# Two-layer trunk: gated linear attention, gMLP, gated feed-forward, final norm

A Trainium2 kernel in raw Bass, and a series of changes to it. Each change is traced through the code, then its result is given.

The kernel runs a two-layer trunk on hand-synchronised engine queues: gated linear attention in 128-token chunks, a feed-forward layer, a gMLP layer, a second feed-forward layer and a final norm. The printed loops and slices give eight token tiles, eight contraction tiles, eight chunks and seven decay levels. Weights and activations are split into float32r high and low parts, ScalarE making the high parts and Pool or VectorE the low ones, and `product` sums three matmuls into one of the eight banks of `ps`. SP loads weights into rings and moves scratch and output tiles. Every reuse of a buffer or bank is ordered by counting semaphores, waits of an engine on its own semaphore included.

## The inputs

The reference program's inputs, by name, type and shape:

~~~text
x: float32 [1, 1024, 1024]
norm_mix: float32 [2, 1024]
norm_ffn: float32 [2, 1024]
norm_final: float32 [1024]
w_ffn_gate: float32 [2, 1024, 2816]
w_ffn_up: float32 [2, 1024, 2816]
w_ffn_down: float32 [2, 2816, 1024]
a_w_in: float32 [1, 1024, 3088]
a_w_gate2: float32 [1, 16, 512]
a_b_gate: float32 [1, 512]
a_g_norm: float32 [1, 256]
a_w_out: float32 [1, 1024, 1024]
b_w_in: float32 [1, 1024, 6144]
b_b_in: float32 [1, 6144]
b_ln_g: float32 [1, 3072]
b_ln_b: float32 [1, 3072]
b_w_s: float32 [1, 8, 128, 128]
b_b_s: float32 [1, 8, 128]
b_w_out: float32 [1, 3072, 1024]
c_w_pw1: float32 [0, 1024, 2048]
c_b_pw1: float32 [0, 2048]
c_w_dw: float32 [0, 31, 1024]
c_b_dw: float32 [0, 1024]
c_ln_g: float32 [0, 1024]
c_ln_b: float32 [0, 1024]
c_w_pw2: float32 [0, 1024, 1024]
c_b_pw2: float32 [0, 1024]
d_w_in: float32 [0, 1024, 2608]
d_pe_k: float32 [0, 32, 64]
d_w_ck1: float32 [0, 2048, 256]
d_w_ck2: float32 [0, 256, 64]
d_pe_v: float32 [0, 32, 64]
d_w_cv1: float32 [0, 2048, 256]
d_w_cv2: float32 [0, 256, 64]
d_w_out: float32 [0, 1024, 1024]
~~~

## The kernel

This version passes the check below. Parts that the changes do not touch are left out, as marked.

~~~python
from contextlib import ExitStack
import numpy as np
import concourse.bass as bass
from concourse import mybir
F32 = mybir.dt.float32
FR = mybir.dt.float32r
U8 = mybir.dt.uint8
ALU = mybir.AluOpType
ACT = mybir.ActivationFunctionType
P = 128
EPS = 1e-6
BANK = 512
GLA_HEADS = 4
GLA_TAU = 16.0
STAGES = 4
LEVELS = [64, 32, 16, 8, 4, 2, 1]
class WeightBlocks:
    def __init__(self, phases):
        self.phase, self.slot, self.landed, self.before = {}, [], [], []
        value, last = [0] * STAGES, [0] * STAGES
        for name, iterations, dmas, slots in phases:
            self.phase[name] = (len(self.slot), len(dmas))
# ... lines 23 to 38 left out
def trunk_kernel(nc, x, norm_mix, norm_ffn, norm_final, w_ffn_gate, w_ffn_up, w_ffn_down,
# ... lines 40 to 42 left out
    _, S, D = x.shape
    F = w_ffn_gate.shape[2]
    KT = D // P
    TT = S // P
    HALVES = S // BANK
    H = GLA_HEADS
    DK, DV = D // (2 * H), D // H
    RANK = a_w_gate2.shape[1]
    o_k, o_v, o_g, o_a = H * DK, 2 * H * DK, 2 * H * DK + H * DV, 2 * H * DK + 2 * H * DV
    CH = P
    E = b_w_out.shape[1]
    G = b_w_s.shape[1]
    GC = E // G
    GE = GC // P
    FC = 256
    FT = FC // P
    FSTEPS = F // FC
# ... lines 60 to 62 left out
    qk_d = nc.dram_tensor("qk_scratch", (2 * H, P, S), F32).ap()
    v_d = nc.dram_tensor("v_scratch", (S, D), F32).ap()
    al_d = nc.dram_tensor("a_lr_scratch", (RANK, S), F32).ap()
    u_d = nc.dram_tensor("gmlp_v_scratch", (G, TT, P, GC), F32).ap()
# ... lines 67 to 73 left out
    with ExitStack() as top:
        def make(stack, name, shape, dt=F32):
            return stack.enter_context(nc.sbuf_tensor(name, shape, dt))
        def sb(name, shape, dt=F32):
            return make(top, name, shape, dt)
        def sem(name):
            return top.enter_context(nc.semaphore(name))
        ps = top.enter_context(nc.psum_tensor("ps", [P, 8, BANK], F32))
        RING = 6144
# ... lines 83 to 94 left out
        def ga(name, shape, dt=F32):
            return make(gla, name, shape, dt)
# ... lines 97 to 196 left out
        def wait(eng, s, value):
            if not isinstance(value, int) or value > 0:
                eng.wait_ge(s, value)
        def ring(main, more, at, n):
            return main[:, at:at + n] if at < RING else more[:, at - RING:at - RING + n]
        def w_hi(at, n):
            return ring(w_hi_main, w_hi_more, at, n)
        def w_lo(at, n):
            return ring(w_lo_main, w_lo_more, at, n)
        def f32(ap):
            return ap.bitcast(F32)
        def k4(ap):
            return ap.rearrange("p (k t) -> p k t", k=4)
        def tile(t):
            return slice(t * P, (t + 1) * P)
        def half(h):
            return slice(h * BANK, (h + 1) * BANK)
        def of(i, per, k):
            return i * per + k
        def at_gla(m, k):
            return (m % 2) * 8 * BANK + k * BANK
        def at_ffn(b):
            return b * BANK
        def at_gv(b):
            return b * GC
        def at_gp(b):
            return b * GC if b < 8 else 8 * GC + (b - 8) * BANK
# ... lines 224 to 234 left out
        def src_gv(i, b):
            g = i * 2 + b // 8
            return [(0, GC, b_w_in[0, (b % 8) * P:(b % 8 + 1) * P, bass.ds(g * GC + E, GC)])]
# ... lines 238 to 267 left out
        def cut_hi(act, name, i, b, used):
            slot, landed, _, _ = blocks.at(name, i, b)
            at, n = place(name, b)
            wait(act, staged[slot], landed)
            if used is not None:
                wait(act, used[0], used[1])
            nc.scalar.activation(w_hi(at, n), stage[:, slot, 0:n], ACT.Copy).then_inc(w_hi_done, 1)
# ... lines 275 to 280 left out
        def block_cut(pe, name, i, b):
            wait(pe, w_lo_done, blocks.at(name, i, b)[2])
        def product(pe, bank, s_hi, s_lo, m_hi_, m_lo_, k, last):
            pe.matmul(bank, s_hi, m_hi_, start=(k == 0), stop=False)
            pe.matmul(bank, s_hi, m_lo_, start=False, stop=False)
            return pe.matmul(bank, s_lo, m_hi_, start=False, stop=last)
        def norm_square(act, n, t, source, slot):
            nc.scalar.activation(slot, source, ACT.Square,
                                 accum_out=stats[:, n, 0, t:t + 1]).then_inc(squared[n], 1)
            act.wait_ge(squared[n], t + 1)
            nc.scalar.activation(stats[:, n, 1, t:t + 1], stats[:, n, 0, t:t + 1], ACT.Sqrt,
                                 bias=eps_col[:, 0:1], scale=1.0 / D).then_inc(rooted[n], 1)
        def norm_apply(dve, n, t, source, slot):
            dve.wait_ge(rooted[n], t + 1)
            nc.vector.reciprocal(stats[:, n, 2, t:t + 1], stats[:, n, 1, t:t + 1]).then_inc(inverted[n], 1)
            dve.wait_ge(inverted[n], t + 1)
            dve.wait_ge(gain_ld, 16 * (n + 1))
            nc.vector.scalar_tensor_tensor(out=slot, in0=source, scalar=stats[:, n, 2, t:t + 1], in1=gain_bc[:, :],
                                           op0=ALU.mult, op1=ALU.mult).then_inc(normed[n], 1)
        def turn_bank(t, b):
            return 2 * b + (0 if t in (0, 2, 4) else 1)
        def norm_turn(pe, n, t, slot):
            pe.wait_ge(normed[n], t + 1)
            wait(pe, x_lo_done[n], 2 * (t - 1 if t < 6 else t))
            for k in range(KT):
                mm = pe.transpose(ps[:, turn_bank(t, k // 4), tile(k % 4)], slot[:, tile(k)], ident[:, :])
                if k % 4 == 3:
                    mm.then_inc(turned[n], 1)
        def norm_hi(act, n, t):
            for b in range(2):
                act.wait_ge(turned[n], 2 * t + b + 1)
                nc.scalar.activation(x_hi[:, 4 * b:4 * b + 4, tile(t)], k4(ps[:, turn_bank(t, b), :]),
                                     ACT.Copy).then_inc(x_hi_done[n], 1)
        def norm_lo(dve, n, t):
            for b in range(2):
                dve.wait_ge(x_hi_done[n], 2 * t + b + 1)
                nc.vector.tensor_tensor(x_lo[:, 4 * b:4 * b + 4, tile(t)], k4(ps[:, turn_bank(t, b), :]),
                                        f32(x_hi[:, 4 * b:4 * b + 4, tile(t)]),
                                        ALU.subtract).then_inc(x_lo_done[n], 1)
        def x_slot(t):
            return (x_in if t % 4 < 2 else x_more)[:, t % 2, :]
        vn_flat = vn[:, :, :].rearrange("p t c -> p (t c)")
        def out_slot(t):
            s = t % 5
            return work[:, s, :] if s < 2 else vn_flat[:, (s - 2) * D:(s - 1) * D]
        def level(ap, b):
            return ap.rearrange("p (m two b) -> p m two b", two=2, b=b)
        qk_flat = qk[:, :, :].rearrange("p h t -> p (h t)")
        q_all, k_all = qk_flat[:, 0:H * CH], qk_flat[:, H * CH:2 * H * CH]
        NL = len(LEVELS)
        NC = S // CH
        vb, vg, v_bias = vn[:, 0:2, :], vn[:, 2:6, :], vn[:, 6:8, :]
        def loop(eng, n, body):
            body(0, False)
            with eng.Fori(1, n - 1) as i:
                body(i, False)
            body(n - 1, True)
        block = top.enter_context(nc.Block())
        @block.sync
        def _(sp):
            def load_x(t):
                wait(sp, normed[0], t - 3)
                sp.dma_start(x_slot(t), x_d[t]).then_inc(x_ld[t % 4], 16)
            load_x(0)
            sp.dma_start(gain_bc[:, :], norm_mix[0].partition_broadcast(P)).then_inc(gain_ld, 16)
# ... lines 346 to 365 left out
            def chunk_loads(col, which):
# ... lines 367 to 369 left out
                elif which == "xc":
                    sp.dma_start(f32(xc_hi[:, :, :]), f32(x_hi[:, :, cols])).then_inc(xc_ld, 16)
                    sp.dma_start(f32(xc_lo[:, :, :]), f32(x_lo[:, :, cols])).then_inc(xc_ld, 16)
                elif which == "qk":
# ... lines 374 to 376 left out
            for m in range(4):
# ... lines 378 to 380 left out
                if m == 3:
                    sp.wait_ge(turned[0], 2 * TT)
                    sp.wait_ge(x_lo_done[0], 2 * TT)
                    sp.wait_ge(al_stored, 16)
                    chunk_loads(0, "al")
                    chunk_loads(0, "xc")
                for j in range(8):
# ... lines 388 to 394 left out
                    else:
                        sp.wait_ge(v_copied, 8 * (m // 2) + j + 1)
                        dst = v_d[tile(j), half(m // 2)]
                    sp.dma_start(dst, evac[:, q % 4, :]).then_inc(evac_stored[q % 4], 16)
                    if q == 25:
                        for s in range(4):
                            sp.wait_ge(evac_stored[s], 16 * 6)
                        chunk_loads(0, "qk")
            for s in range(4):
                sp.wait_ge(evac_stored[s], 16 * 8)
            chunk_loads(0, "v")
            for b in range(8):
                load_block(sp, "gla", 0, 40 + b)
            def at(value):
                return value if isinstance(value, int) else sp.snap(value)
            def move_y(c, col):
                sp.wait_ge(y_lo_done, of(c, 2, 2))
                cols = bass.ds(col, CH)
                sp.dma_start(f32(x_hi[:, :, cols]), f32(y_hi[:, :, :])).then_inc(y_moved, 16)
                sp.dma_start(f32(x_lo[:, :, cols]), f32(y_lo[:, :, :])).then_inc(y_moved, 16)
            def chunk(c, last):
                before, after = at((c - 1) * CH), at((c + 1) * CH)
                if not isinstance(c, int) or c > 0:
                    move_y(c - 1, before)
                if not last:
                    sp.wait_ge(g_ready, of(c, 2, 2))
                    if not isinstance(c, int) or c < NC - 2:
                        chunk_loads((c + 2) * CH, "al")
                    chunk_loads(after, "xc")
                    sp.wait_ge(qk_decayed, of(c, 2, 2))
                    sp.wait_ge(z_done, of(c, NL, NL))
                    sp.wait_ge(level_ready, of(c, NL + 1, 1))
                    chunk_loads(after, "qk")
                    sp.wait_ge(s_ready, of(c, 2, 2))
                    chunk_loads(after, "v")
            def residual(t):
                sp.dma_start(resid[:, t, :], x_d[t]).then_inc(xr_ld[t // 3 > 0], 16)
            sp.wait_ge(z_ready, 1)
            chunk_loads(CH, "al")
# ... lines 434 to 438 left out
            for b in range(48, 52):
                load_block(sp, "gla", 0, b)
            sp.wait_ge(g_ready, 2 * NC)
            residual(0)
            residual(1)
            sp.wait_ge(qk_decayed, 2 * NC - 1)
            sp.wait_ge(z_done, NL * NC)
            sp.wait_ge(level_ready, (NL + 1) * (NC - 1) + 1)
            residual(2)
            for b in range(52, 56):
                load_block(sp, "gla", 0, b)
            sp.wait_ge(o_ready, 2 * NC)
            for t in range(3, TT):
                residual(t)
# ... lines 453 to 461 left out
            def ffn_loads(layer):
                name = f"ffn{layer}"
                def step(i, last):
                    for b in range(8, 12):
                        load_block(sp, name, i, b)
                    if not last:
                        for b in range(8):
                            load_block(sp, name, i + 1, b)
                loop(sp, FSTEPS, step)
# ... lines 471 to 500 left out
            def group_loads(g):
                small_loads(g)
                v_loads(g)
# ... lines 504 to 535 left out
                else:
                    for b in range(8):
                        load_block(sp, "ffn1", 0, b)
            loop(sp, G, gp)
            sp.wait_ge(normed[3], TT)
            sp.dma_start(gain_bc[:, :], norm_final.partition_broadcast(P)).then_inc(gain_ld, 16)
            ffn_loads(1)
            for t in range(TT):
                sp.wait_ge(normed[4], t + 1)
                sp.dma_start(out_d[t], out_slot(t)).then_inc(out_stored[t % 5], 16)
            for s in range(5):
                sp.wait_ge(out_stored[s], 16 * ((TT - 1 - s) // 5 + 1))
        @block.gpsimd
        def _(pool):
            nc.gpsimd.memset(ones[:, :], 1.0).then_inc(consts_set, 1)
            nc.gpsimd.memset(eps_col[:, :], EPS).then_inc(consts_set, 1)
            for b in range(8):
                cut_lo(pool, "gla", 0, b)
            pool.wait_ge(wa_hi_done, 1)
            nc.gpsimd.tensor_tensor(wa_lo[:, :, :], wa_stage[:, :, :], f32(wa_hi[:, :, :]),
                                    ALU.subtract).then_inc(wa_lo_done, 1)
            for b in range(8, 40):
                cut_lo(pool, "gla", 0, b)
            def chunk(c, last):
                pool.wait_ge(bcum_done, c + 1)
                for n, b in enumerate(LEVELS):
                    bv, ev = level(bcum[:, :], b), level(ebuf[:, n % 2, :], b)
                    edge = bv[:, :, 0, b - 1:b].to_broadcast([P, H * CH // (2 * b), b])
                    wait(pool, z_done, of(c, NL, max(n - 1, 0)))
                    nc.gpsimd.tensor_tensor(ev[:, :, 1, :], bv[:, :, 1, :], edge, ALU.subtract)
                    nc.gpsimd.tensor_tensor(ev[:, :, 0, :], edge, bv[:, :, 0, :],
                                            ALU.subtract).then_inc(exponent_done, 1)
                    if n == 1 and isinstance(c, int) and c == 0:
                        for b5 in range(40, 48):
                            cut_lo(pool, "gla", 0, b5)
                pool.wait_ge(g_silu, of(c, 2, 2))
                gv_ = g_sb[:, :].rearrange("p (h e) -> p h e", h=H)
                for h in range(H):
                    gain = nc.gpsimd.tensor_tensor(gv_[:, h, :], gv_[:, h, :], gnorm_bc[:, :], ALU.mult)
                gain.then_inc(g_gained, 1)
                if last:
                    for b in range(48, 64):
                        cut_lo(pool, "gla", 0, b)
            pool.wait_ge(const_ld, 16 * 6)
            loop(pool, NC, chunk)
            for b in range(8):
                cut_lo(pool, "ffn0", 0, b)
            def ffn_cuts(layer, after):
                name = f"ffn{layer}"
                def step(i, last):
# ... lines 586 to 626 left out
        def _(act):
# ... lines 628 to 646 left out
            def softplus(c):
                act.wait_ge(z_exp, c + 1)
                nc.scalar.activation(soft[:, :], soft[:, :], ACT.Ln, bias=1.0).then_inc(z_soft, 1)
            for m in range(4):
                for j in range(8):
# ... lines 652 to 654 left out
                    if m % 2 == 0:
                        q = 8 * m + j
                        act.wait_ge(proj_ready, q + 1)
                        wait(act, evac_stored[q % 4], 16 * (q // 4))
                        nc.scalar.activation(evac[:, q % 4, :], ps[:, 4 + q % 4, :], ACT.Copy).then_inc(qk_copied, 1)
                    if m == 1 and j == 0:
# ... lines 661 to 667 left out
            def turn_hi(c):
                wait(act, y_moved, of(c, 32, 0))
                for b in range(2):
                    act.wait_ge(y_turned, of(c, 2, b + 1))
                    nc.scalar.activation(y_hi[:, 4 * b:4 * b + 4, :], k4(ps[:, 6 + b, :]), ACT.Copy
                                         ).then_inc(y_hi_done, 1)
            def cumulated(c):
                act.wait_ge(cum_ready, c + 1)
                wait(act, exponent_done, of(c, NL, 0))
                wait(act, last_exp, of(c, 1, 0))
                nc.scalar.activation(bcum[:, :], ps[:, 3, :], ACT.Copy, scale=1.0 / GLA_TAU).then_inc(bcum_done, 1)
            def chunk(c, last):
                first = isinstance(c, int) and c == 0
                def expo(n):
                    act.wait_ge(exponent_done, of(c, NL, n + 1))
                    nc.scalar.activation(ebuf[:, n % 2, :], ebuf[:, n % 2, :], ACT.Exp).then_inc(exp_done, 1)
                expo(0)
                expo(1)
                if first:
                    for b in range(8):
                        cut_hi(act, "gla", 0, 40 + b, gla_used(3))
                act.wait_ge(bcum_done, c + 1)
                wait(act, o_ready, of(c, 2, 0))
                nc.scalar.activation(q_dec[:, :, :], bcum[:, :].rearrange("p (h t) -> p h t", h=H), ACT.Exp
                                     ).then_inc(q_exp, 1)
                if not last:
                    exp_abs(c + 1)
                expo(2)
                if not first:
                    turn_hi(c - 1)
                expo(3)
                if not last:
                    softplus(c + 1)
                expo(4)
                if not last:
                    wait(act, k_turned, of(c, 1, 0))
                    for h in range(H):
                        nc.scalar.activation(k_dec[:, h, :], bcum[:, tile(h)], ACT.Exp, scale=-1.0,
                                             bias=bcum[:, h * CH + CH - 1:h * CH + CH]).then_inc(k_exp, 1)
                    wait(act, state_done, of(c, H, 2))
                    nc.scalar.activation(eb_last[:, :], bcum[:, CH - 1::CH], ACT.Exp).then_inc(last_exp, 1)
                expo(5)
                expo(6)
                if not last:
                    cumulated(c + 1)
                wait(act, y_turned, of(c, 2, 0))
                for b in range(2):
                    act.wait_ge(g_ready, of(c, 2, b + 1))
                    nc.scalar.activation(g_sb[:, half(b)], ps[:, b, :], ACT.Silu).then_inc(g_silu, 1)
                if not last:
                    act.wait_ge(k_turned, c + 1)
                    wait(act, s_ready, of(c, 2, 0))
                    nc.scalar.activation(k_dec_t[:, :, :], k4(ps[:, 2, :]), ACT.Copy).then_inc(k_dec_t_done, 1)
                    act.wait_ge(log_a_done, c + 2)
                else:
                    for b in range(48, 56):
                        cut_hi(act, "gla", 0, b, gla_used(4))
                for h in range(H):
                    act.wait_ge(o_ready, of(c, 2, h // 2 + 1))
                    nc.scalar.activation(soft[:, 0:DV], ps[:, 6 + h // 2, (h % 2) * DV:(h % 2 + 1) * DV],
                                         ACT.Square, accum_out=ostat[:, 0, h:h + 1]).then_inc(o_sq, 1)
                    act.wait_ge(o_sq, of(c, H, h + 1))
                nc.scalar.activation(ostat[:, 1, :], ostat[:, 0, :], ACT.Sqrt, bias=eps_col[:, 0:1],
                                     scale=1.0 / DV).then_inc(o_root, 1)
            cumulated(0)
            loop(act, NC, chunk)
            turn_hi(NC - 1)
            for b in range(56, 64):
                cut_hi(act, "gla", 0, b, gla_used(5))
            for t in range(TT + 2):
                if t < TT:
                    act.wait_ge(ao_added, TT + t + 1)
                    wait(act, turned[1], 2 * (t - 1))
                    norm_square(act, 1, t, resid[:, t, :], work[:, t % 2, :])
                    if t < 4:
                        cut_hi(act, "ffn0", 0, 2 * t, gla_used(6))
# ... lines 744 to 746 left out
            def ffn_act(layer, n, after):
                s, name = fsem[layer], f"ffn{layer}"
                before = (go_ready, 16 * G) if layer else gla_used(7)
                def step(i, last):
# ... lines 751 to 765 left out
                    for t in range(TT + (2 if after else 0)):
                        if t < TT:
                            act.wait_ge(s["down_added"], 16 * i + 2 * t + 2)
                            if after:
                                wait(act, turned[n], 2 * (t - 1))
                                if t < 4:
                                    cut_hi(act, after, 0, 2 * t, (s["up_ready"], of(i, 4, 4)))
                                    cut_hi(act, after, 0, 2 * t + 1, (s["up_ready"], of(i, 4, 4)))
                            else:
                                wait(act, out_stored[t % 5], 16 * (t // 5))
                            norm_square(act, n, t, resid[:, t, :], work[:, t % 2, :] if after else out_slot(t))
                        if after and t >= 2:
                            norm_hi(act, n, t - 2)
                loop(act, FSTEPS, step)
            ffn_act(0, 2, "gv")
            def gv(i, last):
                for par in range(2):
                    for t in range(TT):
                        act.wait_ge(gv_biased, of(i, 16, 8 * par + t + 1))
                        wait(act, gv_stat, of(i, 16, 8 * par + t - 3))
# ... lines 786 to 827 left out
                        cut_hi(act, "ffn1", 0, 6, (go_ready, 16 * G))
                        cut_hi(act, "ffn1", 0, 7, (go_ready, 16 * G))
                    if t >= 2:
                        norm_hi(act, 3, t - 2)
            loop(act, G, gp)
            ffn_act(1, 4, None)
        @block.vector
        def _(dve):
            for t in range(TT):
                norm_apply(dve, 0, t, x_slot(t), xn0[:, t % 2, :])
                if t >= 1:
                    norm_lo(dve, 0, t - 1)
            norm_lo(dve, 0, TT - 1)
            dve.wait_ge(const_ld, 16 * 6)
            nc.vector.tensor_copy(masks[:, :, :], mask_stage[:, :, :]).then_inc(masks_made, 1)
            dve.wait_ge(masks_made, 1)
            nc.vector.memset(state[:, :, :], 0.0).then_inc(state_done, 1)
            nc.vector.memset(att[:, :, :], 0.0).then_inc(state_done, 1)
            def log_sigmoid(c):
                dve.wait_ge(z_soft, c + 1)
                wait(dve, cum_ready, of(c, 1, 0))
                nc.vector.scalar_tensor_tensor(out=log_a[:, :], in0=ps[:, 2, :], scalar=0.0, in1=soft[:, :],
                                               op0=ALU.min, op1=ALU.subtract).then_inc(log_a_done, 1)
            def scale_q(c):
                dve.wait_ge(qk_ld, of(c, 16, 16))
                nc.vector.tensor_scalar(q_all, q_all, float(DK) ** -0.5, None, ALU.mult).then_inc(q_scaled, 1)
            for m in (1, 3):
                for j in range(8):
                    q = 8 * m + j
                    dve.wait_ge(proj_ready, q + 1)
                    dve.wait_ge(evac_stored[q % 4], 16 * (q // 4))
                    nc.vector.tensor_copy(evac[:, q % 4, :], ps[:, 4 + q % 4, :]).then_inc(v_copied, 1)
                    if m == 3 and j == 4:
                        dve.wait_ge(al_ld, 16)
                        log_sigmoid(0)
                    if m == 3 and j == 6:
                        scale_q(0)
            dve.wait_ge(state_done, 2)
            def turn_lo(c):
                for b in range(2):
# ... lines 868 to 870 left out
            def chunk(c, last):
                first = isinstance(c, int) and c == 0
                dve.wait_ge(q_scaled, c + 1)
                def keep(n):
                    dve.wait_ge(level_ready, of(c, NL + 1, n + 1))
                    if n == 0:
                        wait(dve, o_ready, of(c, 2, 0))
                    else:
                        dve.wait_ge(level_kept, of(c, NL + 1, n))
                    nc.vector.tensor_copy(tick[:, :], eps_col[:, :])
                    nc.vector.copy_predicated(att[:, :, :], masks[:, n:n + 1, :].to_broadcast([P, H, CH]),
                                              k4(ps[:, 4 + n % 2, :])).then_inc(level_kept, 1)
                for n, b in enumerate(LEVELS):
                    dve.wait_ge(exp_done, of(c, NL, n + 1))
                    if n >= 2:
                        dve.wait_ge(level_ready, of(c, NL + 1, n))
                    else:
                        wait(dve, level_ready, of(c, NL + 1, 0))
                    ev, zv = level(ebuf[:, n % 2, :], b), level(zbuf[:, n % 2, :], b)
                    nc.vector.tensor_tensor(zv[:, :, 1, :], ev[:, :, 1, :], level(q_all, b)[:, :, 1, :], ALU.mult)
                    nc.vector.tensor_tensor(zv[:, :, 0, :], ev[:, :, 0, :], level(k_all, b)[:, :, 0, :],
                                            ALU.mult).then_inc(z_done, 1)
                    keep(n)
                    if n == 2 and not first:
                        turn_lo(c - 1)
                    if n == 3 and not last:
                        log_sigmoid(c + 1)
                    if n == 5:
                        dve.wait_ge(q_exp, c + 1)
                        nc.vector.tensor_tensor(q_dec[:, :, :], q_dec[:, :, :], qk[:, 0:H, :], ALU.mult
                                                ).then_inc(qk_decayed, 1)
                        if not last:
                            dve.wait_ge(k_exp, of(c, H, H))
                            nc.vector.tensor_tensor(k_dec[:, :, :], k_dec[:, :, :], qk[:, H:2 * H, :], ALU.mult
                                                    ).then_inc(qk_decayed, 1)
                keep(NL)
                if not last:
                    scale_q(c + 1)
                    dve.wait_ge(last_exp, c + 1)
                    for h in range(H):
                        dve.wait_ge(s_ready, of(c, 2, h // 2 + 1))
                        nc.vector.scalar_tensor_tensor(
                            out=state[:, h, :], in0=state[:, h, :], scalar=eb_last[:, h:h + 1],
                            in1=ps[:, 3 - h // 2, (h % 2) * DV:(h % 2 + 1) * DV], op0=ALU.mult, op1=ALU.add
                        ).then_inc(state_done, 1)
                dve.wait_ge(o_root, c + 1)
                nc.vector.reciprocal(ostat[:, 2, :], ostat[:, 1, :]).then_inc(o_inv, 1)
                dve.wait_ge(o_inv, c + 1)
                dve.wait_ge(g_gained, c + 1)
                for h in range(H):
                    y = nc.vector.scalar_tensor_tensor(
                        out=g_sb[:, h * DV:(h + 1) * DV], in0=ps[:, 6 + h // 2, (h % 2) * DV:(h % 2 + 1) * DV],
                        scalar=ostat[:, 2, h:h + 1], in1=g_sb[:, h * DV:(h + 1) * DV], op0=ALU.mult, op1=ALU.mult)
                y.then_inc(y_done, 1)
# ... lines 925 to 943 left out
            def add_down(i, ready, added, n, turned_too, behind=None):
                def normalised(t):
                    return work[:, t % 2, :] if turned_too else out_slot(t)
                for t in range(TT):
                    for ch in range(2):
                        q = 2 * t + ch
                        dve.wait_ge(ready, of(i, 16, q + 1))
                        nc.vector.tensor_tensor(resid[:, t, half(ch)], resid[:, t, half(ch)], ps[:, 4 + q % 4, :],
                                                ALU.add).then_inc(added, 1)
                    if behind is not None and t >= 4:
                        behind(t)
                    if n is not None:
                        if t >= 1:
                            norm_apply(dve, n, t - 1, resid[:, t - 1, :], normalised(t - 1))
                        if t >= 2 and turned_too:
                            norm_lo(dve, n, t - 2)
                if n is not None:
                    norm_apply(dve, n, TT - 1, resid[:, TT - 1, :], normalised(TT - 1))
                    if turned_too:
                        norm_lo(dve, n, TT - 2)
                        norm_lo(dve, n, TT - 1)
            def ffn_dve(layer, n):
                s = fsem[layer]
                def step(i, last):
                    for p in range(4):
                        hf, j = p // 2, p % 2
                        dve.wait_ge(s["silu_done"], of(i, 4, p + 1))
                        dve.wait_ge(s["up_ready"], of(i, 4, p + 1))
                        wait(dve, s["h_hi_done"], of(i, 4, p - 1))
                        nc.vector.tensor_tensor(prod[:, p % 2, :], work[:, 0, half(p % 2)], ps[:, 2 + p % 2, :],
                                                ALU.mult).then_inc(s["prod_done"], 1)
                        dve.wait_ge(s["h_hi_done"], of(i, 4, p + 1))
# ... lines 976 to 1014 left out
            def gp(g, last):
# ... lines 1016 to 1019 left out
                for q in range(6):
# ... lines 1021 to 1028 left out
                    dve.wait_ge(gu_gelu, of(g, 6, q + 1))
                    nc.vector.tensor_tensor(t1, t1, work[:, 0, half(q % 2)], ALU.mult).then_inc(m_done, 1)
                    dve.wait_ge(m_hi_done, of(g, 6, q + 1))
                    nc.vector.tensor_tensor(m_lo[:, e, half(hf)], t1, f32(m_hi[:, e, half(hf)]), ALU.subtract
                                            ).then_inc(m_lo_done, 1)
                def centre_two(t):
                    centre(g + 1, 2 * (t - 4), 2)
# ... lines 1036 to 1039 left out
        def _(pe):
            pe.wait_ge(const_ld, 16)
            for t in range(TT // 2):
                norm_turn(pe, 0, t, xn0[:, t % 2, :])
            pe.wait_ge(x_lo_done[0], TT)
            def gate_logits(c):
                pe.wait_ge(al_ld, of(c, 16, 16))
                if not isinstance(c, int) or c > 0:
                    pe.wait_ge(state_done, of(c, H, 2 - H))
                pe.matmul(ps[:, 2, :], al_c[:, :], w_gate2[:, :], start=True, stop=False)
                pe.matmul(ps[:, 2, :], ones[:, :], b_gate[:, :], start=False, stop=True).then_inc(z_ready, 1)
            def cumulate(c):
                pe.wait_ge(log_a_done, c + 1)
                for h in range(H):
                    mm = pe.matmul(ps[:, 3, tile(h)], log_a[:, tile(h)], causal[:, :], start=True, stop=True)
                mm.then_inc(cum_ready, 1)
            for m in range(4):
                if m == 1:
                    pe.wait_ge(wa_lo_done, 1)
                    for h in range(HALVES):
                        for k in range(KT):
                            mm = product(pe, ps[0:RANK, 2 * h, :], wa_hi[:, k, :], wa_lo[:, k, :],
                                         x_hi[:, k, half(h)], x_lo[:, k, half(h)], k, k == KT - 1)
                        mm.then_inc(al_ready, 1)
                for j in range(8):
                    q = 8 * m + j
                    if q == 4:
                        pe.wait_ge(x_lo_done[0], 2 * TT)
                    if q == 28:
                        pe.wait_ge(const_ld, 16 * 6)
                        pe.wait_ge(consts_set, 2)
                        gate_logits(0)
                    if q == 31:
                        cumulate(0)
                    if j < 4 and m:
                        wait(pe, qk_copied if m % 2 else v_copied, 8 * ((m - 1) // 2) + j + 5)
                    elif j >= 4:
                        wait(pe, v_copied if m % 2 else qk_copied, 8 * (m // 2) + j - 3)
                    for k in range(KT):
                        if j == 0:
                            block_cut(pe, "gla", 0, 8 * m + k)
                        at = at_gla(m, k)
                        if m % 2 == 0:
                            col = at + (j % H) * P
                            mm = product(pe, ps[:, 4 + q % 4, :], w_hi(col, P), w_lo(col, P),
                                         x_hi[:, k, half(j // H)], x_lo[:, k, half(j // H)], k, k == KT - 1)
                        else:
                            pe_s = (x_hi[:, k, tile(j)], x_lo[:, k, tile(j)])
                            pe.matmul(ps[:, 4 + q % 4, :], pe_s[0], w_hi(at, BANK), start=(k == 0), stop=False)
                            pe.matmul(ps[:, 4 + q % 4, :], pe_s[0], w_lo(at, BANK), start=False, stop=False)
                            mm = pe.matmul(ps[:, 4 + q % 4, :], pe_s[1], w_hi(at, BANK), start=False,
                                           stop=(k == KT - 1))
                    mm.then_inc(proj_ready, 1)
                    if q < 4:
                        norm_turn(pe, 0, 4 + q, xn0[:, q % 2, :])
            pe.wait_ge(state_done, 2)
            def turn_y(c):
                pe.wait_ge(y_done, c + 1)
                for k in range(KT):
                    mm = pe.transpose(ps[:, 6 + k // 4, tile(k % 4)], g_sb[:, tile(k)], ident[:, :])
                    if k % 4 == 3:
                        mm.then_inc(y_turned, 1)
            def chunk(c, last):
                first = isinstance(c, int) and c == 0
                def gate(b, k0, k1):
                    if b == 0:
                        pe.wait_ge(xc_ld, of(c, 32, 32))
                    if k0 == 0:
                        wait(pe, g_silu, of(c, 2, b - 1))
                    for k in range(k0, k1):
                        if first:
                            block_cut(pe, "gla", 0, 8 * (4 + b) + k)
                        at = at_gla(4 + b, k)
                        mm = product(pe, ps[:, b, :], xc_hi[:, k, :], xc_lo[:, k, :], w_hi(at, BANK), w_lo(at, BANK),
                                     k, k == KT - 1)
                    if k1 == KT:
                        mm.then_inc(g_ready, 1)
                def lvl(n):
                    if not first or n >= 2:
                        pe.wait_ge(level_kept, of(c, NL + 1, n - 1))
                    else:
                        pe.wait_ge(v_copied, 13 if n == 0 else 16)
                    if n == 0:
                        pe.wait_ge(q_scaled, c + 1)
                    else:
                        pe.wait_ge(z_done, of(c, NL, n))
                    for h in range(H):
                        z = zbuf[:, (n - 1) % 2, tile(h)]
                        mm = pe.matmul(ps[:, 4 + n % 2, tile(h)], qk[:, H + h, :] if n == 0 else z,
                                       qk[:, h, :] if n == 0 else z, start=True, stop=True)
                    mm.then_inc(level_ready, 1)
                lvl(0)
                gate(0, 0, KT)
                lvl(1)
                if not last:
                    gate_logits(c + 1)
                if not first:
                    turn_y(c - 1)
                lvl(2)
                gate(1, 0, KT // 2)
                lvl(3)
                lvl(4)
                gate(1, KT // 2, 6)
                if not last:
                    cumulate(c + 1)
                lvl(5)
                gate(1, 6, 7)
                lvl(6)
                gate(1, 7, KT)
                lvl(7)
                if not last:
                    pe.wait_ge(qk_decayed, of(c, 2, 2))
                    for h in range(H):
                        mm = pe.transpose(ps[:, 2, tile(h)], k_dec[:, h, :], ident[:, :])
                    mm.then_inc(k_turned, 1)
                if last:
                    pe.wait_ge(qk_decayed, 2 * c + 1)
                wait(pe, y_lo_done, of(c, 2, 0))
                wait(pe, state_done, of(c, H, 2))
                pe.wait_ge(level_kept, of(c, NL + 1, NL + 1))
                pe.wait_ge(v_ld, of(c, 16, 16))
                for h in range(H):
# ... lines 1162 to 1175 left out
            for q in range(2 * TT):
# ... lines 1177 to 1179 left out
                    pe.wait_ge(y_moved, 32 * (t + 1))
                if q == 2:
                    pe.wait_ge(y_lo_done, 2 * NC)
                for k in range(KT):
                    if t == 0:
                        block_cut(pe, "gla", 0, 48 + 8 * ch + k)
                    at = at_gla(6 + ch, k)
                    mm = product(pe, ps[:, 4 + q % 4, :], x_hi[:, k, tile(t)], x_lo[:, k, tile(t)], w_hi(at, BANK),
                                 w_lo(at, BANK), k, k == KT - 1)
                    if q == 1 and k == 3:
                        turn_y(NC - 1)
                mm.then_inc(ao_ready, 1)
                if ch and t >= 2:
                    norm_turn(pe, 1, t - 2, work[:, (t - 2) % 2, :])
            def ffn_pe(layer, n_in, n):
                s, name = fsem[layer], f"ffn{layer}"
                def step(i, last):
                    first = isinstance(i, int) and i == 0
                    for p in range(4):
                        hf, j = p // 2, p % 2
                        if first:
                            pe.wait_ge(x_lo_done[n_in], TT + 2 if p == 0 else 2 * TT)
                        wait(pe, s["silu_done"], of(i, 4, p - 1))
                        for which, bank in ((0, p % 2), (1, 2 + p % 2)):
                            if which:
                                wait(pe, s["prod_done"], of(i, 4, p - 1))
                            for k in range(KT):
                                if p == 0 and which == 0:
                                    block_cut(pe, name, i, k)
                                col = at_ffn(k) + which * FC + j * P
                                mm = product(pe, ps[:, bank, :], w_hi(col, P), w_lo(col, P), x_hi[:, k, half(hf)],
                                             x_lo[:, k, half(hf)], k, k == KT - 1)
                                if first and p == 0 and which == 0 and k == 3:
                                    norm_turn(pe, n_in, TT - 2, work[:, (TT - 2) % 2, :])
                            mm.then_inc(s["up_ready" if which else "gate_ready"], 1)
                            if first and p == 0 and which == 0:
                                norm_turn(pe, n_in, TT - 1, work[:, (TT - 1) % 2, :])
                    for t in range(TT):
                        if t % 4 == 0:
                            pe.wait_ge(s["h_lo_done"], of(i, 4, 2 + t // 2))
                        for ch in range(2):
                            q = 2 * t + ch
                            wait(pe, s["down_added"], of(i, 16, q - 3))
                            for k in range(FT):
                                if q == 0 or (q == 1):
                                    block_cut(pe, name, i, 8 + 2 * k + ch)
                                at = at_ffn(8 + 2 * k + ch)
                                mm = product(pe, ps[:, 4 + q % 4, :], h_hi[:, k, tile(t)], h_lo[:, k, tile(t)],
                                             w_hi(at, BANK), w_lo(at, BANK), k, k == FT - 1)
                            mm.then_inc(s["down_ready"], 1)
                        if last and n != 4 and t >= 2:
                            norm_turn(pe, n, t - 2, work[:, (t - 2) % 2, :])
                loop(pe, FSTEPS, step)
            ffn_pe(0, 1, 2)
            def gv(i, last):
                first = isinstance(i, int) and i == 0
                for par in range(2):
                    for t in range(TT):
                        if first and par == 0:
                            pe.wait_ge(x_lo_done[2], 2 * t + 2)
                        wait(pe, gv_biased, of(i, 16, 8 * par + t - 3))
                        for k in range(KT):
# ... lines 1242 to 1296 left out
_INS = ["x", "norm_mix", "norm_ffn", "norm_final", "w_ffn_gate", "w_ffn_up", "w_ffn_down",
# ... lines 1298 to 1305 left out
def kernel(**inputs):
# ... lines 1307 to 1312 left out
    for name, a in given.items():
        arrays[f"in_{name}"] = a
        args.append(nc.dram_tensor(f"in_{name}", a.shape, mybir.dt.from_np(a.dtype), kind="ExternalInput").ap())
    shape = given["x"].shape
    args.append(nc.dram_tensor("out_0", shape, F32, kind="ExternalOutput").ap())
# ... lines 1318 to 1321 left out
~~~

## The check

Each version is built for the chip and then run in the instruction-level simulator with its race detector on. The run must end, and the outputs must be finite and agree with the reference within bounds. A version can fail by a data race (a PSUM bank conflict among them), a semaphore race, a deadlock, NaN or inf, wrong values, a read of memory that it has not written, or a refusal by the build. The simulator fills memory that was never written with NaN and refuses most reads of bytes that still belong to an earlier tile.

## Change 1, to the kernel above

~~~diff
--- before.py
+++ after.py
@@ -1117,8 +1117,6 @@
                 def lvl(n):
                     if not first or n >= 2:
                         pe.wait_ge(level_kept, of(c, NL + 1, n - 1))
-                    else:
-                        pe.wait_ge(v_copied, 13 if n == 0 else 16)
                     if n == 0:
                         pe.wait_ge(q_scaled, c + 1)
                     else:
@@ -1139,14 +1137,11 @@
                 gate(1, 0, KT // 2)
                 lvl(3)
                 lvl(4)
-                gate(1, KT // 2, 6)
+                gate(1, KT // 2, KT)
                 if not last:
                     cumulate(c + 1)
-                lvl(5)
-                gate(1, 6, 7)
-                lvl(6)
-                gate(1, 7, KT)
-                lvl(7)
+                for n in range(5, NL + 1):
+                    lvl(n)
                 if not last:
                     pe.wait_ge(qk_decayed, of(c, 2, 2))
                     for h in range(H):
@@ -1186,9 +1181,9 @@
                     at = at_gla(6 + ch, k)
                     mm = product(pe, ps[:, 4 + q % 4, :], x_hi[:, k, tile(t)], x_lo[:, k, tile(t)], w_hi(at, BANK),
                                  w_lo(at, BANK), k, k == KT - 1)
-                    if q == 1 and k == 3:
-                        turn_y(NC - 1)
                 mm.then_inc(ao_ready, 1)
+                if q == 0:
+                    turn_y(NC - 1)
                 if ch and t >= 2:
                     norm_turn(pe, 1, t - 2, work[:, (t - 2) % 2, :])
             def ffn_pe(layer, n_in, n):
@@ -1198,7 +1193,7 @@
                     for p in range(4):
                         hf, j = p // 2, p % 2
                         if first:
-                            pe.wait_ge(x_lo_done[n_in], TT + 2 if p == 0 else 2 * TT)
+                            pe.wait_ge(x_lo_done[n_in], TT if p == 0 else 2 * TT)
                         wait(pe, s["silu_done"], of(i, 4, p - 1))
                         for which, bank in ((0, p % 2), (1, 2 + p % 2)):
                             if which:
~~~

The change drops the first chunk's `v_copied` waits in `lvl`, runs the rest of `gate(1)` unsplit before `cumulate`, moves `turn_y(NC - 1)` after `q == 0`, and lowers an `x_lo_done` wait to `TT`. Two things are to be checked: whether `q_scaled` and `z_done` order `lvl` after the copies out of `ps` banks 4 and 5, and whether `norm_lo` has finished with bank 0 before `ffn_pe` writes it.

With `m == 3`, the `j == 4` copy empties bank 4 and the `j == 5` copy bank 5. VectorE issues `scale_q(0)` after the `j == 6` copy and the first `z_done` after `j == 7`. The Trainium skill's PSUM page gives VectorE a strict FIFO queue, so `q_scaled >= 1` covers bank 4 before `lvl(0)`, and `z_done >= 1` covers bank 5 before `lvl(1)`. This place holds.

Each `norm_lo` adds 2 to `x_lo_done`, so `TT`, which is 8, covers tiles 0 to 3. That suffices for the operand `half(0)`. `turn_bank`, however, puts tiles 0, 2 and 4 in banks 0 and 2. The last turn before `ffn_pe(0, 1, 2)` is tile 5, in banks 1 and 3, and its own wait is also 8. `block_cut` for block 0 reaches back only to a cut that ScalarE issued at `t == 0`.

With `p == 0` and `which == 0` the first product writes bank 0. Nothing orders it after the `norm_hi` and `norm_lo` reads of tile 4 in that bank, so two engines race there.

Verdict: it fails with a data race.

Result: the version failed with a data race.

~~~text
PsumBankConflict: PSUM bank conflict (core 0): PE WRITE(ps) and the earlier Activation READ(ps) both use PSUM bank 0, partitions 0-31, and nothing orders them: the earlier instruction is Activation instruction #356 and engine PE is only synchronized with Activation instructions through #353. Two engines may not access one 2048-byte PSUM bank within the same 32-partition quadrant at the same time, reads included and whether or not their bytes overlap (here partitions 0-127 on Activation and 0-127 on PE): the bank is one single-ported RAM per partition and the hardware does not arbitrate. On trn2 the NEFF runs to completion and NRT reports TRAINIUM_NC_ERROR_TYPE_PSUM_COLLISION (NRT_EXEC_COMPLETED_WITH_ERR, code 1004), a colliding read can return corrupted data and a colliding Activation or DVE write is mostly dropped; measured for every pairing of a PE write, an Activation read or write and a DVE read or write in one block, clean across quadrants and across banks. Order the two with a semaphore wait, or put them on different banks. (neuron-cc's scheduler fences such pairs, in a pass concourse does not run; Tile serializes the accesses to each PSUM bank.)
[cut]
~~~

## Change 2, to the kernel above

~~~diff
--- before.py
+++ after.py
@@ -674,7 +674,6 @@
             def cumulated(c):
                 act.wait_ge(cum_ready, c + 1)
                 wait(act, exponent_done, of(c, NL, 0))
-                wait(act, last_exp, of(c, 1, 0))
                 nc.scalar.activation(bcum[:, :], ps[:, 3, :], ACT.Copy, scale=1.0 / GLA_TAU).then_inc(bcum_done, 1)
             def chunk(c, last):
                 first = isinstance(c, int) and c == 0
@@ -1198,7 +1197,7 @@
                     for p in range(4):
                         hf, j = p // 2, p % 2
                         if first:
-                            pe.wait_ge(x_lo_done[n_in], TT + 2 if p == 0 else 2 * TT)
+                            pe.wait_ge(x_lo_done[n_in], TT if p == 0 else 2 * TT)
                         wait(pe, s["silu_done"], of(i, 4, p - 1))
                         for which, bank in ((0, p % 2), (1, 2 + p % 2)):
                             if which:
~~~

The change removes the `last_exp` wait from `cumulated` and lowers the first `x_lo_done[n_in]` wait in `ffn_pe` from `TT + 2` to `TT`. Two things are to be checked: whether every read of `bcum`, including the one that fills `eb_last`, is ordered before `cumulated` overwrites it, and whether all readers of the turned tiles in `ps` bank 0 have finished before the first gate product writes there.

`bcum` is read by Pool's subtractions and, on ScalarE, by `q_dec`, the four `k_dec` activations and `eb_last`. `cumulated(1)` now waits only for `cum_ready` and `exponent_done >= 7`. The seventh level's subtractions waited for `z_done` 5, which waited for `exp_done` 5, so that chain vouches for ScalarE through `expo(4)`. `cum_ready` goes back to `log_sigmoid(1)`, issued at `n == 3`. `q_dec` precedes `expo(4)` and is covered. The `k_dec` and `eb_last` reads follow it, and only VectorE waits for their `k_exp` and `last_exp`. The Copy into `bcum` therefore has no wait behind those reads. The pages measure stale reads behind a write on one queue, not a read overtaken by a later write, so what breaks is the check's rule that issue order is not completion.

`x_lo_done >= TT` means 8, tiles 0 to 3, while `turn_bank` also places tile 4 in bank 0, which the first gate product writes. That is a second race, but `ffn_pe` runs after all chunks, so `bcum` is met first, in chunk 0.

Verdict: it fails with a data race.

Result: the version failed with a data race.

~~~text
RaceCondition: Single-core race (core 0)
WRITE(bcum) without proper synchronization with prior op READ(bcum) which is Activation instruction #113, but this WRITE is only synchronized with Activation instructions through #112.
Prior Instruction I-2639 : ACT Activation out=[dt.float32@k_dec_set:[[512, 128], [1, 128]]] in=[dt.float32@bcum_set:[[512, 128], [1, 128]], dt.float32@bcum_set+127:[[512, 128], [1, 1]], -1, 0] func=ActivationFunctionType.Exp  update:S[k_exp]++1
Current Instruction I-2651 : ACT Activation wait:S[exponent_done]>=7 out=[dt.float32@bcum_set:[[512, 128], [1, 512]]] in=[dt.float32@ps_set+1536:[[4096, 128], [1, 512]], 0, 0.0625, 0] func=ActivationFunctionType.Copy  update:S[bcum_done]++1
~~~

## Change 3, to the kernel above

~~~diff
--- before.py
+++ after.py
@@ -954,11 +954,11 @@
                         behind(t)
                     if n is not None:
                         if t >= 1:
-                            norm_apply(dve, n, t - 1, resid[:, t - 1, :], normalised(t - 1))
+                            norm_apply(dve, n, t - 1, resid[:, t - 1, :], work[:, (t - 1) % 2, :])
                         if t >= 2 and turned_too:
                             norm_lo(dve, n, t - 2)
                 if n is not None:
-                    norm_apply(dve, n, TT - 1, resid[:, TT - 1, :], normalised(TT - 1))
+                    norm_apply(dve, n, TT - 1, resid[:, TT - 1, :], work[:, (TT - 1) % 2, :])
                     if turned_too:
                         norm_lo(dve, n, TT - 2)
                         norm_lo(dve, n, TT - 1)
@@ -1069,8 +1069,6 @@
                         pe.wait_ge(const_ld, 16 * 6)
                         pe.wait_ge(consts_set, 2)
                         gate_logits(0)
-                    if q == 31:
-                        cumulate(0)
                     if j < 4 and m:
                         wait(pe, qk_copied if m % 2 else v_copied, 8 * ((m - 1) // 2) + j + 5)
                     elif j >= 4:
@@ -1092,6 +1090,7 @@
                     mm.then_inc(proj_ready, 1)
                     if q < 4:
                         norm_turn(pe, 0, 4 + q, xn0[:, q % 2, :])
+            cumulate(0)
             pe.wait_ge(state_done, 2)
             def turn_y(c):
                 pe.wait_ge(y_done, c + 1)
~~~

The change makes `norm_apply` in `add_down` always write `work[:, t % 2, :]` instead of `normalised(t)`, and moves `cumulate(0)` from `q == 31` to after the projection loop. Two things are to be checked: whether nothing the tensor engine waits for before the moved `cumulate(0)` depends on its `cum_ready`, and whether the final stores from `out_slot(t)` read the buffer that `norm_apply` wrote.

`cum_ready` is awaited by `cumulated(0)`, which ScalarE reaches only after its projection loop, and by `log_sigmoid(c)`, whose wait `of(c, 1, 0)` is zero and skipped for chunk 0. At `q == 31` the tensor engine needs `v_copied` 12, and VectorE's copies wait for `proj_ready` and `evac_stored`. None of these depends on `cum_ready`, and `log_a_done` 1 comes right after the `j == 4` copy. The moved `cumulate(0)` closes no circle.

For the norms that are turned, `normalised(t)` already was `work[:, t % 2, :]`; only the final norm changes. `out_slot(t)` takes `t % 5`: tiles 0 and 1 lie in `work`, tiles 2 to 4 in `vn_flat`. Now `norm_apply` of tile 2 writes `work[:, 0, :]`, the source of tile 0's store. It waits for `rooted`, `inverted` and `gain_ld`; ScalarE's wait for tile 2 is `16 * (t // 5)`, zero. Nothing before that write waits for `out_stored[0]`, so the write races the DMA's read. Tile 2's store also reads `vn_flat`, which no longer gets the result, but values are compared only after the run.

Verdict: it fails with a data race.

Result: the version failed with a data race.

~~~text
RaceCondition: Single-core race (core 0)
WRITE(work) without proper synchronization with prior op READ(work) that updates out_stored_0 to 16, but this WRITE only waited on out_stored_0 >= 0. The prior op is SDMA packets on HWDGE queue of SP (qSPDynamicHW) engines 0,1,2,3,4,5,6,7,8,9,10,11,12,13,14,15 (#973 on engine 0).
Prior Instruction I-1494 :  SP DMACopy wait:S[normed_4]>=1 out=[dt.float32@out_0_set:[[1024, 128], [1, 1024]]] in=[dt.float32@work_set:[[2048, 128], [1, 1024]]] queue=qSPDynamicHW mode=Copy oob_is_err=True cce_op=AluOpType.bypass single_packet=False ant_dge_precooked=True  update:S[out_stored_0]+=16
[cut]
~~~
